# A change to a kernel

A Trainium2 kernel in raw Bass. Each change is traced through the code before it is run; then its result is given, and at the end why.

## The inputs

From the reference program:

~~~python
D_MODEL = 1024
BATCH = 1
SEQ = 1024
DEPTH = 1
N_META = 16
EPS = 1e-6
ATT_HEADS = 8
Q_LORA = 384
KV_LORA = 256
QK_NOPE = 128
QK_ROPE = 64
V_HEAD = 128
ROPE_THETA = 10000.0
ATT_WIDTH = ATT_HEADS * V_HEAD
Q_BLOCK = 128
SSM_HEADS = 16
SSM_HEAD_DIM = 64
SSM_WIDTH = SSM_HEADS * SSM_HEAD_DIM
SSM_GROUPS = 2
SSM_HEADS_PER_GROUP = SSM_HEADS // SSM_GROUPS
SSM_STATE = 128
CONV_K = 4
CHUNK = 128
CONV_DIM = SSM_WIDTH + 2 * SSM_GROUPS * SSM_STATE
MIX_WIDTH = ATT_WIDTH + SSM_WIDTH
D_FF = 4 * D_MODEL
IN_SPLITS = (Q_LORA, KV_LORA, QK_ROPE, SSM_WIDTH, CONV_DIM, SSM_HEADS)
IN_WIDTH = sum(IN_SPLITS)
IN_OFFSETS = tuple(int(v) for v in np.cumsum(IN_SPLITS)[:-1])
kernel_name = "hymba_mla_ssd_sandwich_layer"
_drawn_inputs = setup_inputs
def setup_inputs(seed: int = 0) -> dict:
    key = jax.random.key(seed)
    ks = jax.random.split(key, 24)
    f32 = jnp.float32
    def nrm(k, shape, fan_in):
        return jax.random.normal(k, shape, f32) * (fan_in ** -0.5)
    def gain(k, shape):
        return 1.0 + 0.05 * jax.random.normal(k, shape, f32)
    dt0 = jnp.exp(jax.random.uniform(ks[10], (DEPTH, SSM_HEADS), f32) * (jnp.log(0.1) - jnp.log(0.001)) + jnp.log(0.001))
    return {
        "x": jax.random.normal(ks[0], (BATCH, SEQ, D_MODEL), f32),
        "meta_tokens": jax.random.normal(ks[1], (N_META, D_MODEL), f32),
        "norm_mix_pre": gain(ks[2], (DEPTH, D_MODEL)),
        "w_in": nrm(ks[3], (DEPTH, D_MODEL, IN_WIDTH), D_MODEL),
        "q_a_norm": gain(ks[4], (DEPTH, Q_LORA)),
        "w_q_up": nrm(ks[5], (DEPTH, Q_LORA, ATT_HEADS * (QK_NOPE + QK_ROPE)), Q_LORA),
        "kv_a_norm": gain(ks[6], (DEPTH, KV_LORA)),
        "w_kv_up": nrm(ks[7], (DEPTH, KV_LORA, ATT_HEADS * (QK_NOPE + V_HEAD)), KV_LORA),
        "conv_w": nrm(ks[8], (DEPTH, CONV_K, CONV_DIM), CONV_K),
        "conv_b": 0.01 * jax.random.normal(ks[9], (DEPTH, CONV_DIM), f32),
        "dt_bias": dt0 + jnp.log(-jnp.expm1(-dt0)),
        "a_log": jnp.log(jax.random.uniform(ks[11], (DEPTH, SSM_HEADS), f32, 1.0, 16.0)),
        "d_skip": gain(ks[12], (DEPTH, SSM_HEADS)),
        "ssm_norm": gain(ks[13], (DEPTH, SSM_WIDTH)),
        "w_out": nrm(ks[14], (DEPTH, MIX_WIDTH, D_MODEL), MIX_WIDTH),
        "norm_mix_post": gain(ks[15], (DEPTH, D_MODEL)),
        "norm_mlp_pre": gain(ks[16], (DEPTH, D_MODEL)),
        "w_mlp_up": nrm(ks[17], (DEPTH, D_MODEL, D_FF), D_MODEL),
        "w_mlp_down": nrm(ks[18], (DEPTH, D_FF, D_MODEL), D_FF),
        "norm_mlp_post": gain(ks[19], (DEPTH, D_MODEL)),
    }
def setup_inputs(seed=0):
    import zlib
    import numpy as np
    out = dict(_drawn_inputs(seed))
    spreads = {}
    factors = {'q_a_norm': 8.0, 'kv_a_norm': 8.0, 'conv_b': 39.329, 'd_skip': 8.0, 'ssm_norm': 8.0}
    for name, (base, spread) in spreads.items():
        noise = np.random.default_rng([zlib.crc32(name.encode()), seed]).standard_normal(out[name].shape)
        drawn = base * np.exp(spread * noise) if base else spread * noise
        out[name] = __import__('jax').numpy.asarray(drawn.astype(out[name].dtype))
    for name, factor in factors.items():
        out[name] = (out[name] * factor).astype(out[name].dtype)
    return out
~~~

## The kernel

This version passes the check below. Parts that the changes do not touch are left out, as marked.

~~~python
import numpy as np
import concourse.bass as bass
from concourse import mybir
F32 = mybir.dt.float32
F32R = mybir.dt.float32r
BF16 = mybir.dt.bfloat16
ALU = mybir.AluOpType
ACT = mybir.ActivationFunctionType
AX = mybir.AxisListType
P = 128
D = 1024
SEQ = 1024
META = 16
POS = SEQ + META
KD = D // P
NT = SEQ // P
QL, KVL, ROPE, NOPE, VH = 384, 256, 64, 128, 128
HEADS = 8
# ... lines 19 to 21 left out
OFF_KV, OFF_KR, OFF_Z, OFF_X, OFF_DT = QL, QL + KVL, QL + KVL + ROPE, QL + KVL + ROPE + SSMW, QL + KVL + ROPE + SSMW + CONVW
SCALE = float((NOPE + ROPE) ** -0.5)
# ... lines 24 to 60 left out
def setup(nc, io):
    k = K()
    k.nc, k.io, k.sem, m = nc, io, Sems(nc), Map(nc)
# ... lines 64 to 83 left out
    k.ps = nc.alloc_psum_tensor("ps", [P, 8, 512], F32)
    dr = lambda n, s, dt: nc.dram_tensor(n, s, dt, kind="Internal").ap()
    k.d_x = dr("d_x", (SEQ, SSMW), F32)
    k.d_xm = dr("d_xm", (META, SSMW), F32)
# ... lines 88 to 95 left out
    k.d_bm = pair("d_bm", (META, GROUPS * STATE))
    k.d_qr = pair("d_qr", (HEADS * ROPE, SEQ))
# ... lines 98 to 104 left out
def by_tile(a, kk, t0=0, n=NT):
# ... lines 106 to 111 left out
def cut_block(pool, k, fam, n, width, turn=0, by_stages=0, at=None):
    pool.wait_ge(k.sem(f"{fam}_landed{n % STAGES}"), 16 * (n // STAGES + 1) + by_stages)
    src = k.stage[:, n % STAGES, 0:width]
    slot = n % RING if at is None else at
    hi, lo = k.whi[:, slot, 0:width], k.wlo[:, slot, 0:width]
    pool.tensor_tensor(hi, src, k.zero[:, 0:1].broadcast_to([P, width]), ALU.add).then_inc(k.sem(fam + "_hi"), 1)
    pool.wait_ge(k.sem(fam + "_hi"), n + 1 + turn)
    pool.tensor_tensor(lo, src, hi.bitcast(F32), ALU.subtract).then_inc(k.sem(fam + "_cut"), 1)
def cut_hi(act, k, fam, n, at=None):
    act.wait_ge(k.sem(f"{fam}_landed{n % STAGES}"), 16 * (n // STAGES + 1))
    slot = n % RING if at is None else at
    act.activation(k.whi[:, slot, :], k.stage[:, n % STAGES, :], ACT.Copy).then_inc(k.sem(fam + "_hi"), 1)
def cut_lo(dve, k, fam, n, at=None):
    slot = n % RING if at is None else at
# ... lines 126 to 132 left out
def pair_weights(sp, k, i):
    for u in range(2):
        src = k.io["w_kv_up"][0].rearrange("(k p) (g u c) -> u g p k c", p=P, g=HEADS // 2, u=2)[u]
        sp.dma_start(k.wv_f[:, :, u, :], src[i][:, :, NOPE:NOPE + VH]).then_inc(k.sem("a_v_in"), 16)
def cut_head(pool, k, h, used=None):
    for n, (src, dst, name) in enumerate(((k.wq_f, k.wq, "a_q_in"), (k.wk_f, k.wk, "a_k_in"))):
# ... lines 139 to 141 left out
        a, hi, lo = (x[:, :, :].rearrange("p a b -> p (a b)") for x in (src, *dst))
# ... lines 143 to 145 left out
def cut_pair(pool, k, i):
    pool.wait_ge(k.sem("a_v_in"), 32 * i + 32)
    a, hi, lo = (x[:, :, :, :].rearrange("p a u b -> p (a u b)") for x in (k.wv_f, *k.wv))
# ... lines 149 to 151 left out
def phase_norm(k):
    nc, sem, m, ps, io = k.nc, k.sem, k.map, k.ps, k.io
# ... lines 154 to 169 left out
    cols = [(OFF_X, 512), (OFF_X + 512, 512), (OFF_X + 1024, 512), (0, QL), (OFF_KV, KVL + ROPE), (OFF_Z, 512), (OFF_Z + 512, 512)]
    k.blocks = [win[P * kk:P * kk + P, c:c + w] for c, w in cols for kk in range(KD)]
    qr_view = wqu.rearrange("k (h c) -> k h c", h=HEADS)[:, :, NOPE:NOPE + ROPE]
# ... lines 173 to 179 left out
    with nc.Block() as block:
# ... lines 181 to 294 left out
        def _(pe):
            def turn(n):
                half, kk = n // KD, n % KD
                pe.wait_ge(sem("xn"), 2 * half + 2)
                pe.wait_ge(sem("xa"), 2 * half + 2)
                if n >= 4:
                    pe.wait_ge(sem("t_lo"), n - 3)
                for i in range(4):
                    mm = pe.transpose(ps[:, BANK[n % 4], P * i:P * i + P], xt[:, 4 * half + i, P * kk:P * kk + P], k.ident[:, :])
                mm.then_inc(sem("turned"), 1)
# ... lines 305 to 317 left out
            for n in range(4):
                turn(n)
# ... lines 320 to 323 left out
            turn(4)
            turn(5)
            for n in range(6, 2 * KD):
                turn(n)
# ... lines 328 to 354 left out
def phase_project(k):
    nc, sem, m, ps, io, hT = k.nc, k.sem, k.map, k.ps, k.io, k.hT
# ... lines 357 to 367 left out
    zs, o = m.at("zs", [P, 4, 512], F32, o)
    o_top = o
    bt = []
    for s in ("hi", "lo"):
        t, o = m.at("btok" + s, [P, NT + 1, P], F32R, o)
        bt.append(t)
    oc = k.o_work
    cqs, oc = m.at("cqs", [P, NT, QL], F32, oc)
    cks, oc = m.at("cks", [P, NT + 1, KVL + ROPE], F32, oc)
# ... lines 377 to 396 left out
    k.dend, od = m.at("dend", T9, F32, od)
# ... lines 398 to 402 left out
    rope, o = m.at("rope", [P, NT + 1, ROPE], F32, o)
# ... lines 404 to 409 left out
    k.cqT, k.ckT, k.qrT = [], [], []
    for lst, name, shape in ((k.cqT, "cqT", [P, QL // P, SEQ]), (k.ckT, "ckT", [P, KVL // P, POS])):
# ... lines 412 to 416 left out
    k.wq, k.wk, k.wv = [], [], []
# ... lines 418 to 429 left out
    for s in ("hi", "lo"):
        t, ow = m.at("wv" + s, [P, KVL // P, 2, VH], F32R, ow)
        k.wv.append(t)
    k.wv_f, ow = m.at("wv_f", [P, KVL // P, 2, VH], F32, ow)
    assert ow <= o_rope
    mt, oh = m.at("mtmp2", [P, 3, META], F32, oh)
    qro, oh = m.at("qro", [P, 2, HEADS, ROPE], F32, oh)
# ... lines 437 to 446 left out
    def chunk_used(eng, c):
        if c < 3:
            eng.wait_ge(sem("x_done"), 4 * c + 4)
        elif c == 3:
            eng.wait_ge(sem("cq_done"), NT)
        elif c == 4:
            eng.wait_ge(sem("ck_done"), NT + 1)
# ... lines 454 to 464 stand in the diff
        step, done = sem(f"qro_step{half}"), sem(f"qro_done{half}")
        a3, b3 = (s[:, 0:256].rearrange("p (t c) -> p t c", c=32) for s in (a, b))
        if t:
            eng.wait_ge(done, t)
        if t >= 2:
            eng.wait_ge(sem("qr_turned"), t - 1)
        eng.tensor_tensor(a3, x[half], cos, ALU.mult).then_inc(step, 1)
        eng.tensor_tensor(b3, x[1 - half], sin, ALU.mult).then_inc(step, 1)
        eng.wait_ge(step, 2 * t + 2)
        eng.tensor_tensor(qro[:, t % 2, :, 32 * half:32 * half + 32], a3, b3, ALU.add if half else ALU.subtract).then_inc(done, 1)
    with nc.Block() as block:
        @block.sync
        def _(sp):
# ... lines 478 to 496 left out
            for f in range(NX):
# ... lines 498 to 504 left out
                if 0 <= q < KD:
                    sent = sem(f"xt_sent{q % 2}")
                    sp.dma_start(k.d_x[:, P * q:P * q + P].rearrange("(t p) n -> p t n", p=P), xt[:, q % 2, 0:NT, :]).then_inc(sent, 16)
                    sp.dma_start(k.d_xm[:, P * q:P * q + P], xt[0:META, q % 2, NT, :]).then_inc(sent, 16)
                elif 0 <= q < NXT:
                    for i in range(2):
                        sp.dma_start(k.d_bm[i][:, P * (q - KD):P * (q - KD) + P], bt[i][0:META, NT, :].bitcast(F32)).then_inc(sem("btm_sent"), 16)
                g = f - 1 - KD
                if 0 <= g < GROUPS:
                    sp.wait_ge(sem("xt0_out"), f)
                    sp.wait_ge(sem("xt1_out"), f)
                    for i in range(2):
                        sp.dma_start(k.d_b[i][:, P * g:P * g + P].rearrange("(t p) n -> p t n", p=P),
                                     bt[i][:, 0:NT, :].bitcast(F32)).then_inc(sem("bt_sent"), 16)
# ... lines 519 to 526 left out
            for g in range(2 * NT):
# ... lines 528 to 530 left out
                sp.dma_start(by_tile(k.d_zT, 4 * c + j, 4 * half, 4), zs[:, g % 4, :].rearrange("p (t n) -> p t n", n=P)).then_inc(sem(f"z_sent{g % 4}"), 16)
# ... lines 532 to 561 left out
        def _(pe):
# ... lines 563 to 612 left out
            for t in range(NT + 1):
# ... lines 614 to 618 left out
                w = KVL + ROPE + SH
# ... lines 620 to 656 left out
            for n in range(13):
                bank = 4 + n % 4
                if n >= 4:
                    pe.wait_ge(sem("lat_lo"), n - 3)
                if n < 6:
                    pe.wait_ge(sem("cq_scaled"), NT)
                elif n < 10:
                    pe.wait_ge(sem("ck_scaled"), NT + 1)
                else:
                    pe.wait_ge(sem("kro_done"), 3)
                half = n % 2
                if n < 12:
                    for i in range(4):
# ... lines 670 to 672 left out
                        elif n < 10:
# ... lines 674 to 683 left out
            def turn_qr(t):
                for half in range(2):
                    pe.wait_ge(sem(f"qro_done{half}"), t + 1)
                if t < 2:
                    pe.wait_ge(sem("lat_lo"), 13)
                else:
                    pe.wait_ge(sem("qrT_lo"), t - 1)
# ... lines 691 to 702 stand in the diff
                    for a, b in PASSES:
# ... lines 704 to 712 stand in the diff
                act.wait_ge(sem("x_turned"), 3 * f + part + 1)
                src = ps[:, 6, :].rearrange("p (a b) -> p a b", b=P) if part == 0 else ps[0:META, 6, 0:P]
                if f < KD:
                    if part == 0 and f >= 2:
                        act.wait_ge(sem(f"xt_sent{f % 2}"), 32 * (f // 2))
                    dst = xt[:, f % 2, 0:4, :] if part == 0 else xt[0:META, f % 2, NT, :]
                    act.activation(dst, src, ACT.Copy).then_inc(sem(f"xt{part}_out"), 1)
                else:
                    if f > KD:
                        act.wait_ge(sem("btm_sent" if part == 2 else "bt_sent"), 32 * (f - KD))
                    dst = bt[0][:, 0:4, :] if part == 0 else bt[0][0:META, NT, :]
                    act.activation(dst, src, ACT.Copy).then_inc(sem("bt_hi"), 1)
                    if part == 0:
                        act.wait_ge(sem("x_turned"), 3 * f + 2)
                        act.activation(bt[0][:, 4:8, :], ps[:, 7, :].rearrange("p (a b) -> p a b", b=P), ACT.Copy).then_inc(sem("bt_hi"), 1)
# ... lines 728 to 769 left out
            for g in range(2 * NT):
# ... lines 771 to 780 left out
                if g == 14:
                    act.wait_ge(sem("p_diff"), 3)
                    act.activation(flat9(k.dend), flat9(pa), ACT.Exp).then_inc(sem("p_exp"), 1)
# ... lines 784 to 787 left out
                act.activation(zs[:, g % 4, :], ps[:, g % 4, :], ACT.Silu).then_inc(sem("zs_done"), 1)
            for n in range(13):
# ... lines 790 to 794 left out
                elif n < 10:
                    kk = (n - 6) // 2
                    act.activation(k.ckT[0][:, kk, META + c0:META + c0 + 512], src, ACT.Copy, scale=col(k, "kva", kk)).then_inc(sem("lat_hi"), 1)
                elif n < 12:
                    act.activation(k.krT[:, META + c0:META + c0 + 512], src, ACT.Copy).then_inc(sem("lat_hi"), 1)
                else:
                    act.wait_ge(sem("lat_mt"), 2)
                    act.activation(k.ckT[0][:, :, 0:META], mt[:, 0:2, :], ACT.Copy).then_inc(sem("lat_hi"), 1)
                    act.activation(k.krT[:, 0:META], mt[:, 2, :], ACT.Copy).then_inc(sem("lat_hi"), 1)
            def raw_qr(t):
                act.wait_ge(sem("qr_done"), t + 1)
# ... lines 806 to 810 left out
                act.activation(zs[:, t % 4, :], ps[:, t % 4, :], ACT.Copy).then_inc(sem("qr_raw"), 1)
# ... lines 812 to 821 left out
        def _(dve):
            dve.memset(pre[:, :, 0:4], 0.0).then_inc(sem("pad_set"), 1)
            dve.memset(ss[:, :], 1.0).then_inc(sem("stat_set"), 1)
            def out_x(f, parts):
# ... lines 826 to 830 left out
                for part in parts:
# ... lines 832 to 837 left out
                    if part < 2:
                        src = ps[:, 6 + part, :].rearrange("p (a b) -> p a b", b=P)
                        hi, lo = (x[:, 4 * part:4 * part + 4, :] for x in bt)
                    else:
                        src = ps[0:META, 6, 0:P]
                        hi, lo = (x[0:META, NT, :] for x in bt)
# ... lines 844 to 878 left out
            wd = [w[:, 0:KD, KVL + ROPE:KVL + ROPE + SH] for w in W]
# ... lines 880 to 895 left out
            for t in range(NT + 1):
                rows = P if t < NT else META
                dve.wait_ge(sem("ck_done"), t + 1)
                dve.tensor_copy(cks[0:rows, t, :], ps[0:rows, t % 4, 0:KVL + ROPE]).then_inc(sem("ck_raw"), 1)
                dve.tensor_copy(k.dt[0:rows, t, :], ps[0:rows, t % 4, KVL + ROPE:KVL + ROPE + SH]).then_inc(sem("ck_out"), 1)
# ... lines 901 to 954 left out
            dve.wait_ge(sem("kro_done"), 2)
            dve.tensor_copy(kro[:, :, ROPE:P], kro[:, :, 0:ROPE]).then_inc(sem("kro_done"), 1)
            tables(dve)
            for n in range(13):
                c0 = 512 * (n % 2)
                src = ps[:, 4 + n % 4, :]
                if n == 12:
# ... lines 962 to 967 left out
                    dve.tensor_tensor(k.ckT[1][:, :, 0:META], mt[:, 0:2, :], k.ckT[0][:, :, 0:META].bitcast(F32), ALU.subtract).then_inc(sem("lat_m"), 1)
                    low = k.krT[ROPE:P, 0:META]
                    dve.tensor_tensor(low, mt[ROPE:P, 2, :], low.bitcast(F32), ALU.subtract).then_inc(sem("lat_lo"), 1)
# ... lines 971 to 975 left out
                elif n < 10:
                    kk = (n - 6) // 2
                    hi, lo = (x[:, kk, META + c0:META + c0 + 512] for x in k.ckT)
                    w = col(k, "kva", kk)
                else:
                    hi = lo = k.krT[ROPE:P, META + c0:META + c0 + 512]
                    src, w = ps[ROPE:P, 4 + n % 4, :], 1.0
                dve.scalar_tensor_tensor(lo, src, w, hi.bitcast(F32), ALU.mult, ALU.subtract).then_inc(sem("lat_lo"), 1)
            def low_qr(t):
                dve.wait_ge(sem("qrT_hi"), t + 1)
                if t >= 2:
                    dve.wait_ge(sem(f"qr_sent{t % 2}"), 32 * (t // 2))
                dve.tensor_tensor(k.qrT[1][:, t % 2, :, :], ps[:, 4 + t % 2, :].rearrange("p (a b) -> p a b", b=P), k.qrT[0][:, t % 2, :, :].bitcast(F32),
# ... lines 989 to 997 stand in the diff
    c = k.sem(name + "_step")
    n = 4 * turn
    if turn:
        dve.wait_ge(k.sem(name + "_done"), 2 * turn)
# ... lines 1002 to 1005 left out
    dve.wait_ge(k.sem(name + "_done"), 2 * turn + 1)
# ... lines 1007 to 1014 left out
def scan_maps(k):
# ... lines 1016 to 1026 left out
    k.xh0, o = pair("xdt0_", [P, SSMW], o)
    k.es, o = m.at("es", [P, 2, 512], F32, o)
# ... lines 1029 to 1036 left out
    k.bt, o = pair("s_bt", [P, GROUPS * STATE], o)
    k.sel, o = m.at("sel", [P, 4, 2, P], F32R, o)
    k.zs, o = m.at("s_z", [P, SSMW], F32, o)
# ... lines 1040 to 1045 left out
def by_heads(a):
    return a.rearrange("p (h c) -> p h c", c=SHD)
def per_head(a, rows=P):
    return a.unsqueeze(2).broadcast_to([rows, SH, SHD])
WO_ORDER = [0, 1, 2, 3, 4, 5, 6, 7, 12, 13, 14, 15, 8, 9, 10, 11]
def phase_attend(k):
    nc, sem, m, ps, io = k.nc, k.sem, k.map, k.ps, k.io
# ... lines 1053 to 1059 left out
    for u in range(2):
        kT[u], o = pair(f"kT{u}", [P, POS], o)
        qT[u], o = pair(f"qT{u}", [P, SEQ], o)
        if u == 0:
            qr[0], o = pair("qr0", [P, SEQ], o)
            both, o = m.at("v", [P, 2, 2, NT + 1, VH], F32R, o)
# ... lines 1066 to 1073 left out
    wq, wk, wv = k.wq, k.wk, k.wv
# ... lines 1075 to 1081 left out
    TURN, OUT, PROJ = 4, 6, 7
# ... lines 1083 to 1086 left out
    def of_block(b):
        return [(i, x) for i, x in enumerate(batches) if x[0] == b]
# ... lines 1089 to 1107 stand in the diff
    AT = (0, 5, 10, 15, 20, 24, 28, NP, NP)
    VPIECES = 5
    V_AT = {3: (0, 1), 4: (2, 3), 5: (4,)}
    with nc.Block() as block:
        @block.sync
        def _(sp):
            def rotated(h, u):
                for i in range(2):
                    for c in range(2):
                        sp.dma_start(qr[u][i][ROPE * c:ROPE * c + ROPE, :].bitcast(F32),
                                     k.d_qr[i].rearrange("(h c) t -> h c t", c=ROPE)[h]).then_inc(sem("a_qr_in"), 16)
            def outputs(h, g):
                sp.wait_ge(sem("a_o_lo"), 2 * h + g + 2)
# ... lines 1121 to 1127 left out
            def store_piece(p):
                t, j = p // 4, p % 4
                for dst, (lo, hi), done, sent in ((k.d_xh, k.xp[0:2], "xp_lo", "xp_sent"), (k.d_xw, k.xp[2:4], "xp_wlo", "xp_wsent")):
                    sp.wait_ge(sem(done), p + 1)
                    for d, src in ((dst[0], hi), (dst[1], lo)):
                        sp.dma_start(d.rearrange("(t p) (j n) -> t j p n", p=P, n=256)[t, j], src[:, :].bitcast(F32)).then_inc(sem(sent), 16)
                if p + 2 < NP:
                    load_piece(p + 2)
# ... lines 1136 to 1141 stand in the diff
                    pair_weights(sp, k, pairs + 1)
                if left >= 2:
# ... lines 1144 to 1146 left out
                if left >= 1:
                    sp.wait_ge(sem("a_s"), NT * h + 1)
                    rotated(h + 1, 1 - u)
# ... lines 1150 to 1155 stand in the diff
            rotated(0, 0)
            head_weights(sp, k, 1)
            load_piece(0)
            load_piece(1)
# ... lines 1160 to 1172 stand in the diff
                sp.dma_start(k.bT[i][:, :, :].bitcast(F32), k.d_bt[i][0]).then_inc(sem("s_bT_in"), 16)
            for i in range(2):
                sp.dma_start(k.cT[i][:, :, :].bitcast(F32), k.d_ct[i][0]).then_inc(sem("s_cT_in"), 16)
            sp.wait_ge(sem("p_xw"), 1)
            sp.dma_start(k.zs[:, :].rearrange("p (k n) -> p k n", n=P), k.d_zT[0]).then_inc(sem("s_z_in"), 16)
# ... lines 1178 to 1181 left out
            for i in range(2):
                sp.dma_start(k.bt[i][:, :].bitcast(F32), rows_of(k.d_b[i], 0)).then_inc(sem("s_bt_in"), 16)
            for i in range(2):
                sp.dma_start(k.xh0[i][:, :].bitcast(F32), rows_of(k.d_xh[i], 0)).then_inc(sem("s_xh_in0"), 16)
# ... lines 1186 to 1189 left out
        def _(pool):
            def next_head(h):
                cut_head(pool, k, h, lambda n: pool.wait_ge(sem("a_proj"), PIECES * (h - 1) + (PIECES if n else 4)))
            for x in v:
                pool.memset(x[:, :, NT, :].bitcast(F32), 0.0).then_inc(sem("a_v_set"), 1)
            def weighted(p):
# ... lines 1196 to 1202 left out
                if p:
                    pool.wait_ge(sem("xp_sent"), 32 * p)
# ... lines 1205 to 1209 left out
                if p:
                    pool.wait_ge(sem("xp_wsent"), 32 * p)
                pool.tensor_tensor(four(df), four(a), by(k.dend), ALU.mult).then_inc(sem("xp_w"), 1)
# ... lines 1213 to 1216 left out
            for h in range(HEADS - 1):
# ... lines 1218 to 1221 left out
                if h % 2 == 0 and h < HEADS - 2:
                    pool.wait_ge(sem("a_vproj"), VPIECES * (h // 2) + VPIECES)
# ... lines 1224 to 1226 left out
            pool.wait_ge(sem("a_proj"), PIECES * HEADS)
            pool.wait_ge(sem("a_vproj"), VPIECES * HEADS // 2)
            for sent in ("xp_sent", "xp_wsent"):
                pool.wait_ge(sem(sent), 32 * NP)
            pool.memset(k.one[:, :], 1.0).then_inc(sem("s_one"), 1)
            pool.memset(k.sel[:, :, :, :].bitcast(F32), 0.0).then_inc(sem("s_sel0"), 1)
            pool.wait_ge(sem("s_sel0"), 1)
            pool.wait_ge(sem("s_pick"), 1)
# ... lines 1235 to 1240 stand in the diff
                                   k.heads[:, 4 * q:4 * q + 4].unsqueeze(2).broadcast_to([P, 4, P]), ALU.mult).then_inc(sem("s_run"), 1)
            pool.wait_ge(sem("a_o"), 2 * HEADS - 2)
# ... lines 1243 to 1247 left out
        @block.tensor
        def _(pe):
# ... lines 1250 to 1259 stand in the diff
                        for a, b in PASSES:
                            mm = pe.matmul(pbank, wq[a][:, kk, :], k.cqT[b][:, kk, 512 * c:512 * c + 512],
                                           start=(kk == 0 and (a, b) == (0, 0)), stop=(kk == KQ - 1 and a == 1))
                else:
                    c0, w = TC[c]
                    for kk in range(KK):
                        for a, b in PASSES:
                            mm = pe.matmul(ps[:, bank, 0:w], wk[a][:, kk, :], k.ckT[b][:, kk, c0:c0 + w],
                                           start=(kk == 0 and (a, b) == (0, 0)), stop=(kk == KK - 1 and a == 1))
                mm.then_inc(sem("a_proj"), 1)
            def values(i, n):
# ... lines 1271 to 1282 stand in the diff
                n, s0 = width(b), start(b)
                if b == 0:
                    pe.wait_ge(sem("a_qr_in"), 64 * h + 64)
                if b in NEED:
                    pe.wait_ge(sem("a_e_lo"), NE * h + NEED[b])
                if b >= 2 or not first:
# ... lines 1289 to 1292 left out
                for i, (c0, c1) in enumerate(tiles):
# ... lines 1294 to 1301 left out
                    pe.matmul(out, qT[u][0][:, q], kT[u][1][:, c0:c1], start=False, stop=False)
                    pe.matmul(out, qT[u][1][:, q], kT[u][0][:, c0:c1], start=False, stop=False)
# ... lines 1304 to 1314 stand in the diff
                        c0 = 0 if p0 + j == 0 else META + P * (p0 + j - 1)
                        mm = pe.transpose(ps[:, turn_bank(b, i), P * j:P * j + P], prob[:, b % 4, c0:c0 + P], k.ident[:, :])
                    mm.then_inc(sem("a_t"), 1)
            def weigh(h, i, u, g):
                pe.wait_ge(sem("a_t_lo"), NB * h + (first_batch[4] if g == 0 else NB))
                pe.wait_ge(sem("a_o_lo"), 2 * h + g + 1)
                if g == 0 and u == 0:
                    pe.wait_ge(sem("a_v_lo"), VPIECES * i + VPIECES)
                last = 4 * g + 3
                for j in range(-1, last + 1):
                    vt = NT if j < 0 else j
                    c0 = P * max(0, j - 4 * g)
                    for a, b in PASSES:
                        mm = pe.matmul(ps[:, OUT, c0:512], v[a][:, u, vt, :], pT[b][:, j + 1, c0:512],
                                       start=(j < 0 and (a, b) == (0, 0)), stop=(j == last and a == 1))
                mm.then_inc(sem("a_o"), 1)
            def scan_start(b):
                if b == 3:
                    pe.wait_ge(sem("s_dup"), 1)
                    pe.wait_ge(sem("a_e_lo"), NE * HEADS)
                    for j in range(2):
                        mm = pe.transpose(ps[:, PROJ, P * j:P * j + P], k.dup[:, j, :, :].rearrange("p a b -> p (a b)"), k.ident[:, :])
                    mm.then_inc(sem("s_run_turned"), 1)
                if b in (5, 6):
                    g = b - 5
                    pe.wait_ge(sem("p_xwlo"), 1)
# ... lines 1341 to 1344 left out
                    for a, b_ in PASSES:
                        mm = pe.matmul(ps[:, PROJ, :], k.bt[a][0:META, P * g:P * g + P], k.xh0[b_][0:META, 512 * g:512 * g + 512],
                                       start=(a == 0 and b_ == 0), stop=(a == 1))
                    mm.then_inc(sem("p_state"), 1)
            def late(h, i, u, more):
                for b in range(3, NT):
                    scores(h, u, b)
                    if not more:
                        scan_start(b)
# ... lines 1354 to 1359 stand in the diff
                    turn(h, b - 2)
                    for n in V_AT.get(b, ())[1:] if u == 0 else ():
                        values(i, n)
            def next_early(h, i, u):
                piece(h + 1, 1 - u, 2)
                scores(h + 1, 1 - u, 0)
                turn(h, NT - 2)
                scores(h + 1, 1 - u, 1)
                piece(h + 1, 1 - u, 3)
                turn(h, NT - 1)
                scores(h + 1, 1 - u, 2)
                piece(h + 1, 1 - u, 4)
                weigh(h, i, u, 1)
                turn(h + 1, 0)
            for n in range(PIECES):
                piece(0, 0, n, True)
            for b in range(3):
                scores(0, 0, b, True)
            turn(0, 0)
# ... lines 1379 to 1381 left out
                    next_early(2 * i + u, i, u)
            late(HEADS - 2, HEADS // 2 - 1, 0, True)
# ... lines 1384 to 1390 stand in the diff
            def high(h, b):
                for i, (_, p0, np_) in of_block(b):
# ... lines 1393 to 1399 left out
                               accum_out=sm[:, b:b + 1]).then_inc(sem("a_exp"), 1)
            def out(h, g):
# ... lines 1402 to 1410 stand in the diff
                src, dst = evac_v(n)
                act.activation(dst[0], src, ACT.Copy).then_inc(sem("a_v_hi"), 1)
            def late(h, i, u, more):
                for b in range(3, NT):
                    for n in V_AT.get(b, ())[:1] if u == 0 else ():
                        values(i, n)
                    if b in (5, 6):
                        exp(h, b)
                        if more:
                            piece(h + 1, 1 - u, b - 5)
# ... lines 1421 to 1427 left out
                    if not more:
                        scan_start(b)
            def scan_start(b):
                xwm = k.es[0:META, :, :].rearrange("p a b -> p (a b)")
# ... lines 1432 to 1437 stand in the diff
                    act.wait_ge(sem("s_st"), 1)
                    act.activation(k.sth[0][:, :], k.state[:, :], ACT.Copy).then_inc(sem("s_sthi"), 1)
            def next_early(h, u):
                piece(h + 1, 1 - u, 2)
                exp(h + 1, 0)
                high(h, NT - 2)
                piece(h + 1, 1 - u, 3)
                high(h, NT - 1)
                exp(h + 1, 1)
                piece(h + 1, 1 - u, 4)
# ... lines 1448 to 1451 left out
            for n in range(PIECES):
                piece(0, 0, n, FIRST_BANKS[n])
# ... lines 1454 to 1467 left out
        def _(dve):
            dve.memset(bias[:, 0:1], 0.0).then_inc(sem("a_o_lo"), 1)
# ... lines 1470 to 1488 left out
                                      ALU.subtract).then_inc(sem("a_t_lo"), 1)
# ... lines 1490 to 1497 stand in the diff
            def values(i, n):
                dve.wait_ge(sem("a_v_hi"), VPIECES * i + n + 1)
# ... lines 1500 to 1506 stand in the diff
                    dve.wait_ge(sem("a_proj"), PIECES * HEADS)
                    dve.wait_ge(sem("a_vproj"), VPIECES * HEADS // 2)
                    for i in range(2):
# ... lines 1510 to 1523 stand in the diff
                    dve.tensor_copy(k.state[:, 512 * g:512 * g + 512], ps[:, PROJ, :]).then_inc(sem("s_st" if g else "p_st"), 1)
# ... lines 1525 to 1527 left out
            def late(h, i, u, more):
                for b in range(3, NT):
                    if not more and b == 3:
# ... lines 1531 to 1538 left out
                    if more and b in (5, 6):
                        piece(h + 1, 1 - u, b - 5)
# ... lines 1541 to 1545 left out
                    if not more:
                        scan_start(b)
            def next_early(h, u):
                most(h + 1, 0)
                normalise(h, NT - 1)
                piece(h + 1, 1 - u, 2)
                low(h, NT - 2)
                most(h + 1, 1)
                piece(h + 1, 1 - u, 3)
# ... lines 1555 to 1558 left out
                piece(h + 1, 1 - u, 4)
# ... lines 1560 to 1562 left out
            for n in range(PIECES):
                piece(0, 0, n, FIRST_BANKS[n])
# ... lines 1565 to 1589 left out
def phase_rest(k):
    nc, sem, m, ps, io = k.nc, k.sem, k.map, k.ps, k.io
# ... lines 1592 to 1623 left out
    run, state, sth, es = k.run, k.state, k.sth, k.es
    bT, cT, bt, sel, zs, pick, one = k.bT, k.cT, k.bt, k.sel, k.zs, k.pick, k.one
    y, o = m.at("s_y", [P, 2, SSMW], F32, k.o_scan)
    xh1, o = pair("xdt1_", [P, SSMW], o)
    xh = (k.xh0, xh1)
# ... lines 1629 to 1660 left out
    dt, acum, nacum, dend, cdec = k.dt, k.acum, k.nacum, k.dend, k.cdec
    ss, v, s_, r, t_, bias = k.st
    rg = dend[:, 0, :]
    W = (k.whi, k.wlo)
    PASSES = ((0, 0), (0, 1), (1, 0))
    heads, by_head = by_heads, per_head
    half = lambda a, g: a[:, 512 * g:512 * g + 512]
# ... lines 1668 to 1686 left out
    def bank_of(n, first):
# ... lines 1688 to 1704 left out
    def table(x, c):
        return [n for n, (y, _) in enumerate(TABLES) if y is x][c]
# ... lines 1707 to 1714 left out
    def room(x, c):
        return [y[:, 2 * c:2 * c + 2, :] for y in next(b for a, b in ROOM if a is x)]
    with nc.Block() as block:
        @block.sync
        def _(sp):
# ... lines 1720 to 1727 left out
            def load_z(t):
                sp.dma_start(zs[:, :].rearrange("p (k n) -> p k n", n=P), k.d_zT[t]).then_inc(sem("s_z_in"), 16)
# ... lines 1730 to 1735 left out
            def load_bt(t):
                for i in range(2):
                    sp.dma_start(bt[i][:, :].bitcast(F32), rows(k.d_b[i], t)).then_inc(sem("s_bt_in"), 16)
# ... lines 1739 to 1763 left out
            def up_blocks(n0, n1):
                for n in range(n0, n1):
                    if n < STAGES:
                        sp.wait_ge(sem("u_cut"), 2 * RING)
                    elif n < 2 * STAGES:
# ... lines 1769 to 1887 left out
        def _(pool):
            def gate(t, g):
# ... lines 1890 to 1895 left out
                pool.tensor_tensor(part, part, half(zs, g), ALU.mult).then_inc(sem("s_gz"), 1)
# ... lines 1897 to 1933 left out
            def combined(G, dst, a, b, op, need):
                pool.wait_ge(sem("x_raw"), of_sub(G, 8, need))
                pool.tensor_tensor(raw(dst), raw(a), raw(b), op).then_inc(sem("x_raw"), 1)
# ... lines 1937 to 1982 left out
        def _(pe):
# ... lines 1984 to 2031 left out
            def update(t):
# ... lines 2033 to 2035 left out
                for g in range(GROUPS):
                    for a, b in PASSES:
                        mm = pe.matmul(ps[:, g, :], bt[a][:, P * g:P * g + P], half(xwh[b], g), start=(a == 0 and b == 0), stop=(a == 1))
# ... lines 2039 to 2137 left out
            def turn(t):
                pe.wait_ge(sem("m_hn"), t + 1)
                if t < 2:
                    pe.wait_ge(sem("m_add"), 4)
                else:
                    pe.wait_ge(sem("m_lo"), 2 * t - 2)
                for c in range(2):
                    for j in range(4):
                        kk = 4 * c + j
                        mm = pe.transpose(ps[:, TURN_BANKS[t % 2][c], P * j:P * j + P], hn[:, t % 2, P * kk:P * kk + P], k.ident[:, :])
                    mm.then_inc(sem("m_turned"), 1)
            def up_bank(g, n, first):
                j, at = place(n)
                if first and n < FT:
# ... lines 2152 to 2154 left out
                for kk in range(KD):
                    soon = first and kk < EARLY
                    if n == 0 and soon:
                        pe.wait_ge(sem("e_cut"), kk + 1)
                    elif n == 0:
                        pe.wait_ge(sem("v_cut"), RING * g + kk + 1 - EARLY)
                    for a, b in PASSES:
                        block_w = early[:, kk, a, :] if soon else W[a][:, kk, :]
                        mm = pe.matmul(ps[:, bank_of(n, first), :], block_w[:, P * j:P * j + P], HM[b][:, kk, at],
# ... lines 2164 to 2211 left out
            for i in range(2, len(UNITS)):
                mm_unit(i)
                if i in TURNS:
                    turn(TURNS[i])
# ... lines 2216 to 2218 left out
            turn(NT - 2)
            up_bank(0, 2, True)
            turn(NT - 1)
# ... lines 2222 to 2249 left out
        def _(act):
# ... lines 2251 to 2264 left out
            def expo(t, q):
# ... lines 2266 to 2268 left out
                for j in range(4):
                    mm = act.activation(es[:, q % 2, P * j:P * j + P], ps[:, SEG[q % 2], P * j:P * j + P], ACT.Exp, bias=nacum[:, t, 4 * q + j:4 * q + j + 1])
# ... lines 2271 to 2359 left out
            def high(g, n, first=False):
                j, at = place(n)
                act.wait_ge(sem("v_up"), UP * g + n + 1)
                bank = ps[:, bank_of(n, first), :]
# ... lines 2364 to 2479 left out
        def _(dve):
            def mul(t, q):
# ... lines 2482 to 2484 left out
                e = es[:, q % 2, :].rearrange("p (a b) -> p a b", b=P)
# ... lines 2486 to 2491 left out
            def skipped(t, q):
# ... lines 2493 to 2495 left out
                for e in range(2):
                    own = slice(64 * e, 64 * e + 64)
                    dst = y[own, t % 2, 2 * P * q:2 * P * q + 2 * P].rearrange("p (r l) -> p r l", l=P)
# ... lines 2499 to 2618 left out
            def step(dst, a, b, op, raw=None):
# ... lines 2620 to 2624 left out
                dve.tensor_tensor(dst, a, b, op).then_inc(sem("x_tstep"), 1)
# ... lines 2626 to 2872 left out
~~~

## The check

Each version is built for the chip and then run in the instruction-level simulator with its race detector on. The run must end, and the outputs must be finite and agree with the reference within bounds. A version can fail by a data race, a semaphore race, a deadlock, NaN or inf, wrong values, a read of memory that it has not written, or a refusal by the build. The simulator fills memory that was never written with NaN and refuses most reads of bytes that still belong to an earlier tile.

## Change 1, to the kernel above

~~~diff
--- before.py
+++ after.py
@@ -454,11 +454,11 @@
         else:
             eng.wait_ge(sem("z_done"), NT * (c - 4))
     def rotate_half(eng, t, half, a, b):
-        eng.wait_ge(sem("qr_raw"), t + 1)
+        eng.wait_ge(sem("qr_raw" if half else "qr_done"), t + 1)
         if t == 0:
             eng.wait_ge(sem("rope_in"), 16)
             eng.wait_ge(sem("kro_done"), 2)
-        q = zs[:, t % 4, :].rearrange("p (h c) -> p h c", c=ROPE)
+        q = (zs[:, t % 4, :] if half else ps[:, t % 4, :]).rearrange("p (h c) -> p h c", c=ROPE)
         x = (q[:, :, 0:32], q[:, :, 32:64])
         cos = rope[:, t, 0:32].unsqueeze(1).broadcast_to([P, HEADS, 32])
         sin = rope[:, t, 32:64].unsqueeze(1).broadcast_to([P, HEADS, 32])
@@ -691,12 +691,13 @@
                 for i in range(4):
                     mm = pe.transpose(ps[:, 4 + t % 2, P * i:P * i + P], qro[:, t % 2, 2 * i:2 * i + 2, :].rearrange("p a b -> p (a b)"), k.ident[:, :])
                 mm.then_inc(sem("qr_turned"), 1)
-            pe.wait_ge(sem("lat_lo"), 13)
+            pe.wait_ge(sem("lat_lo"), 6)
             for t in range(NT):
                 if t < 4:
                     pe.wait_ge(sem("zs_done"), 2 * NT)
                 else:
                     pe.wait_ge(sem("qr_raw"), t - 3)
+                    pe.wait_ge(sem("qro_step0"), 2 * (t - 3))
                 for kk in range(KQ):
                     if t == 0:
                         pe.wait_ge(sem("w_cut"), nb + kk + 1)
@@ -704,9 +705,10 @@
                         mm = pe.matmul(ps[:, t % 4, :], k.cqT[a][:, kk, P * t:P * t + P], W[b][:, (nb + kk) % RING, :],
                                        start=(kk == 0 and (a, b) == (0, 0)), stop=(kk == KQ - 1 and a == 1))
                 mm.then_inc(sem("qr_done"), 1)
-                if t:
-                    turn_qr(t - 1)
-            turn_qr(NT - 1)
+                if t >= 2:
+                    turn_qr(t - 2)
+            for t in (NT - 2, NT - 1):
+                turn_qr(t)
         @block.scalar
         def _(act):
             def out_x(f, part):
@@ -989,9 +991,10 @@
                                   ALU.subtract).then_inc(sem("qrT_lo"), 1)
             for t in range(NT):
                 rotate_half(dve, t, 0, ta, tb)
-                if t:
-                    low_qr(t - 1)
-            low_qr(NT - 1)
+                if t >= 2:
+                    low_qr(t - 2)
+            for t in (NT - 2, NT - 1):
+                low_qr(t)
             dve.wait_ge(sem("p_exp"), 1)
             dve.tensor_tensor(k.dend[:, :, :], k.dend[:, :, :], k.dt[:, :, :], ALU.mult).then_inc(sem("p_dtd"), 1)
 def rotate(dve, k, x1, x2, cos, sin, a, b, out1, out2, name, turn):
@@ -1089,19 +1092,23 @@
     FIRST_BANKS = (7, 6, 5, 4, 2)
     PIECE = (("q", 0), ("k", 0), ("k", 1), ("q", 1), ("k", 2))
     NEED = {0: 2, 2: 3, 4: 4, 5: 5}
+    def piece_bank(n):
+        return OUT if n == 2 else PROJ
     def turn_bank(b, i):
         return OUT if b == NT - 1 and i == NB - 1 else TURN + i % 2
-    def evacs(n, u, bank=PROJ):
+    def evacs(n, u, bank):
         pbank = ps[:, bank, :]
         kind, c = PIECE[n]
         if kind == "q":
             return [(pbank, [x[:, 512 * c:512 * c + 512] for x in qT[u]])]
         c0, w = TC[c]
         return [(ps[:, bank, 0:w], [x[:, c0:c0 + w] for x in kT[u]])]
+    def v_bank(n):
+        return (OUT, PROJ)[n % 2]
     def evac_v(n):
         if n == VPIECES - 1:
-            return ps[0:META, OUT, 0:2 * VH].rearrange("p (u c) -> p u c", u=2), [x[0:META, :, NT, :] for x in v]
-        return ps[:, OUT, :].rearrange("p (t u c) -> p t u c", t=2, u=2), [x[:, :, 2 * n:2 * n + 2, :].rearrange("p u t c -> p t u c") for x in v]
+            return ps[0:META, v_bank(n), 0:2 * VH].rearrange("p (u c) -> p u c", u=2), [x[0:META, :, NT, :] for x in v]
+        return ps[:, v_bank(n), :].rearrange("p (t u c) -> p t u c", t=2, u=2), [x[:, :, 2 * n:2 * n + 2, :].rearrange("p u t c -> p t u c") for x in v]
     PIECES = 5
     NE = PIECES
     NP = 4 * NT
@@ -1136,6 +1143,14 @@
             def pieces(h, first, last):
                 for p in list(range(AT[h], AT[h + 1]))[first:last]:
                     store_piece(p)
+            def meta_loads():
+                for sent in ("xp_sent", "xp_wsent"):
+                    sp.wait_ge(sem(sent), 32 * NP)
+                sp.wait_ge(sem("a_proj"), PIECES * HEADS)
+                sp.wait_ge(sem("a_vproj"), VPIECES * HEADS // 2)
+                sp.dma_start(k.zs[0:META, :], k.d_xm).then_inc(sem("s_start_in"), 16)
+                for i in range(2):
+                    sp.dma_start(k.bt[i][0:META, :].bitcast(F32), k.d_bm[i]).then_inc(sem("s_start_in"), 16)
             def head(h, u, left, pairs=None):
                 if pairs is not None:
                     sp.wait_ge(sem("a_v_cut"), 2 * pairs + 2)
@@ -1150,6 +1165,8 @@
                 pieces(h, 2, 3)
                 outputs(h, 0)
                 pieces(h, 3, None)
+                if left == 1:
+                    meta_loads()
                 outputs(h, 1)
             for q in range(2):
                 sp.wait_ge(sem(f"qr_sent{q}"), 32 * NT // 2)
@@ -1160,13 +1177,6 @@
             for h in range(HEADS - 2):
                 head(h, h % 2, 2, h // 2 if h % 2 == 0 else None)
             head(HEADS - 2, 0, 1)
-            for sent in ("xp_sent", "xp_wsent"):
-                sp.wait_ge(sem(sent), 32 * NP)
-            sp.wait_ge(sem("a_proj"), PIECES * HEADS)
-            sp.wait_ge(sem("a_vproj"), VPIECES * HEADS // 2)
-            sp.dma_start(k.zs[0:META, :], k.d_xm).then_inc(sem("s_start_in"), 16)
-            for i in range(2):
-                sp.dma_start(k.bt[i][0:META, :].bitcast(F32), k.d_bm[i]).then_inc(sem("s_start_in"), 16)
             for n in range(STAGES):
                 load_block(sp, k, "u", n, k.wo_blocks[n])
             for i in range(2):
@@ -1235,6 +1245,11 @@
             for e in range(2):
                 pool.tensor_tensor(k.sel[:, :, e, 64 * e:64 * e + 64], k.pick[:, :].bitcast(F32).unsqueeze(2).broadcast_to([P, 4, 64]),
                                    k.zero[:, 0:4].unsqueeze(2).broadcast_to([P, 4, 64]), ALU.add).then_inc(sem("s_sel"), 1)
+            xm, xwm = k.zs[0:META, :], k.es[0:META, :, :].rearrange("p a b -> p (a b)")
+            pool.wait_ge(sem("s_start_in"), 16 * 3)
+            pool.tensor_tensor(by_heads(xwm), by_heads(xm), per_head(k.dend[0:META, NT, :], META), ALU.mult).then_inc(sem("p_xw"), 1)
+            pool.wait_ge(sem("p_xwhi"), 1)
+            pool.tensor_tensor(k.xh0[1][0:META, :], xwm, k.xh0[0][0:META, :].bitcast(F32), ALU.subtract).then_inc(sem("p_xwlo"), 1)
             pool.wait_ge(sem("s_run_lo"), 1)
             for q in range(SH // 4):
                 pool.tensor_tensor(k.run[0][:, 4 * q:4 * q + 4, :], k.turned[:, 0, :].bitcast(F32).unsqueeze(1).broadcast_to([P, 4, P]),
@@ -1250,10 +1265,12 @@
             def piece(h, u, n, first=False):
                 if n < 2:
                     pe.wait_ge(sem("a_cut"), 4 * h + 2 + 2 * n)
-                bank = FIRST_BANKS[n] if first else PROJ
+                bank = FIRST_BANKS[n] if first else piece_bank(n)
                 pbank = ps[:, bank, :]
-                if not first:
-                    pe.wait_ge(sem("a_e_lo"), NE * h + n)
+                if not first and n == 2:
+                    pe.wait_ge(sem("a_o_lo"), 2 * h)
+                elif not first:
+                    pe.wait_ge(sem("a_e_lo"), NE * h + (2 if n == 3 else n))
                 kind, c = PIECE[n]
                 if kind == "q":
                     for kk in range(KQ):
@@ -1271,12 +1288,14 @@
                 if n == 0:
                     pe.wait_ge(sem("a_v_cut"), 2 * i + 2)
                     pe.wait_ge(sem("a_o_lo"), 4 * i + 1)
+                elif n == 1:
+                    pe.wait_ge(sem("a_e_lo"), 2 * NE * i + NE)
                 else:
-                    pe.wait_ge(sem("a_v_lo"), VPIECES * i + n)
+                    pe.wait_ge(sem("a_v_lo"), VPIECES * i + n - 1)
                 for j, c0 in [(0, 0)] if n == VPIECES - 1 else [(j, META + P * (2 * n + j)) for j in range(2)]:
                     for kk in range(KK):
                         for a, b in PASSES:
-                            mm = pe.matmul(ps[:, OUT, 2 * VH * j:2 * VH * j + 2 * VH], k.ckT[a][:, kk, c0:c0 + P], wv[b][:, kk, :, :].rearrange("p u c -> p (u c)"),
+                            mm = pe.matmul(ps[:, v_bank(n), 2 * VH * j:2 * VH * j + 2 * VH], k.ckT[a][:, kk, c0:c0 + P], wv[b][:, kk, :, :].rearrange("p u c -> p (u c)"),
                                            start=(kk == 0 and (a, b) == (0, 0)), stop=(kk == KK - 1 and a == 1))
                 mm.then_inc(sem("a_vproj"), 1)
             def scores(h, u, b, first=False):
@@ -1304,11 +1323,13 @@
                     for a in range(2):
                         mm = pe.matmul(out, qr[u][a][:, q], k.krT[:, c0:c1], start=False, stop=(a == 1))
                 mm.then_inc(sem("a_s"), 1)
-            def turn(h, b):
+            def turn(h, b, more=True):
                 pe.wait_ge(sem("a_p"), NT * h + b + 1)
                 for i, (_, p0, np_) in of_block(b):
                     if turn_bank(b, i) == OUT:
                         pe.wait_ge(sem("a_o_lo"), 2 * h + 2)
+                        if more:
+                            pe.wait_ge(sem("a_e_lo"), NE * h + NE + 3)
                     elif i >= 2:
                         pe.wait_ge(sem("a_t_lo"), NB * h + i - 1)
                     for j in range(np_):
@@ -1354,6 +1375,8 @@
                     for n in V_AT.get(b, ())[:1] if u == 0 else ():
                         values(i, n)
                     if more and b in (5, 6):
+                        if b == 5 and u == 0:
+                            pe.wait_ge(sem("a_v_lo"), VPIECES * i + 4)
                         piece(h + 1, 1 - u, b - 5)
                     if b == 6:
                         weigh(h, i, u, 0)
@@ -1384,7 +1407,7 @@
             next_early(HEADS - 2, HEADS // 2 - 1, 0)
             late(HEADS - 1, HEADS // 2 - 1, 1, False)
             for b in (NT - 2, NT - 1):
-                turn(HEADS - 1, b)
+                turn(HEADS - 1, b, False)
             weigh(HEADS - 1, HEADS // 2 - 1, 1, 1)
         @block.scalar
         def _(act):
@@ -1402,9 +1425,9 @@
                 act.wait_ge(sem("a_o"), 2 * h + g + 1)
                 act.wait_ge(sem(f"a_sent{g}"), 32 * h + 1)
                 act.activation(oT[0][:, g, :], ps[:, OUT, :], ACT.Copy).then_inc(sem("a_o_hi"), 1)
-            def piece(h, u, n, bank=PROJ):
+            def piece(h, u, n, bank=None):
                 act.wait_ge(sem("a_proj"), PIECES * h + n + 1)
-                for src, dst in evacs(n, u, bank):
+                for src, dst in evacs(n, u, piece_bank(n) if bank is None else bank):
                     act.activation(dst[0], src, ACT.Copy).then_inc(sem("a_e_hi"), 1)
             def values(i, n):
                 act.wait_ge(sem("a_vproj"), VPIECES * i + n + 1)
@@ -1432,6 +1455,7 @@
                 if b == 3:
                     act.wait_ge(sem("s_run_turned"), 1)
                     act.activation(k.turned[:, :, :].rearrange("p a b -> p (a b)"), ps[:, PROJ, 0:2 * P], ACT.Copy).then_inc(sem("s_run_hi"), 1)
+                if b == 4:
                     act.wait_ge(sem("p_xw"), 1)
                     act.activation(k.xh0[0][0:META, :], xwm, ACT.Copy).then_inc(sem("p_xwhi"), 1)
                 if b == NT - 1:
@@ -1490,8 +1514,8 @@
             def out(h, g):
                 dve.wait_ge(sem("a_o_hi"), 2 * h + g + 1)
                 dve.tensor_tensor(oT[1][:, g, :], ps[:, OUT, :], oT[0][:, g, :].bitcast(F32), ALU.subtract).then_inc(sem("a_o_lo"), 1)
-            def piece(h, u, n, bank=PROJ):
-                e = evacs(n, u, bank)
+            def piece(h, u, n, bank=None):
+                e = evacs(n, u, piece_bank(n) if bank is None else bank)
                 dve.wait_ge(sem("a_e_hi"), NE * h + n + 1)
                 for src, dst in e:
                     dve.tensor_tensor(dst[1], src, dst[0].bitcast(F32), ALU.subtract).then_inc(sem("a_e_lo"), 1)
@@ -1500,7 +1524,6 @@
                 src, dst = evac_v(n)
                 dve.tensor_tensor(dst[1], src, dst[0].bitcast(F32), ALU.subtract).then_inc(sem("a_v_lo"), 1)
             def scan_start(b):
-                xm, xwm = k.zs[0:META, :], k.es[0:META, :, :].rearrange("p a b -> p (a b)")
                 if b == 2:
                     for sent in ("xp_sent", "xp_wsent"):
                         dve.wait_ge(sem(sent), 32 * NP)
@@ -1510,14 +1533,10 @@
                         mm = dve.tensor_copy(k.dup[:, :, i, :], k.acum[:, 0:NT, :].rearrange("p (j a) b -> p j (a b)", j=2))
                     mm.then_inc(sem("s_dup"), 1)
                     dve.tensor_tensor(k.pick[:, :], k.heads[:, SH:SH + 4], k.heads[:, SH + 4:SH + 8], ALU.add).then_inc(sem("s_pick"), 1)
-                    dve.wait_ge(sem("s_start_in"), 16 * 3)
-                    dve.tensor_tensor(by_heads(xwm), by_heads(xm), per_head(k.dend[0:META, NT, :], META), ALU.mult).then_inc(sem("p_xw"), 1)
                 if b == 3:
                     dve.wait_ge(sem("s_run_hi"), 1)
                     low = k.turned[64:P, :, :]
                     dve.tensor_tensor(low, ps[64:P, PROJ, 0:2 * P].rearrange("p (a b) -> p a b", b=P), low.bitcast(F32), ALU.subtract).then_inc(sem("s_run_lo"), 1)
-                    dve.wait_ge(sem("p_xwhi"), 1)
-                    dve.tensor_tensor(k.xh0[1][0:META, :], xwm, k.xh0[0][0:META, :].bitcast(F32), ALU.subtract).then_inc(sem("p_xwlo"), 1)
                 if b in (5, 6):
                     g = b - 5
                     dve.wait_ge(sem("p_state"), g + 1)
~~~

### Trace

1. Diff, in order.
 - `rotate_half`: half 0 (DVE) waits `qr_done` and reads `ps[:, t % 4]`; half 1 keeps `qr_raw` and `zs`.
 - PE qr loop: first wait is `lat_lo` 6, adds `qro_step0` 2(t-3), `turn_qr` lags by two. DVE `low_qr` lags by two.
 - `piece_bank`: piece 2 in OUT (6), others PROJ (7). `v_bank`: even n OUT, odd PROJ.
 - SP: `meta_loads` moves into head 6, before `outputs(h, 1)`.
 - Pool takes `p_xw` and `p_xwlo` from DVE.
 - PE waits change in `piece`, `values`, `turn`, plus `a_v_lo` 5i+4 in `late`.
 - ACT moves `p_xwhi` to b == 4. ACT and DVE pieces follow the new banks.

2. Is the DVE operand legal? `x[half]` is one PSUM input, `cos` is SBUF, and the output `a3` is SBUF. One tensor input from PSUM is allowed. The multiply by `sin` has the same shape. The producer is matmul t, announced by `qr_done` t+1.

3. Can PE overwrite a bank still being read? At t=4 bank 0 is rewritten after `qr_raw` 1 (ACT copy of tile 0) and `qro_step0` 2. DVE increments `step` once per multiply, two per tile, so 2 means both reads of tile 0 ended. At t=7 the values are 4 and 6, for tile 3. The slots match.

4. Do ACT and DVE meet in one bank? `raw_qr(t)` waits `qr_done` t+1 and copies `ps[:, t % 4, :]`; DVE now waits for that same count and reads the same bank. Nothing printed separates the two reads. The Trainium skill's PSUM page counts a ScalarE read with a VectorE read in one bank and quadrant as a collision on silicon. No bytes are written by either, so a detector built on write conflicts has nothing to report; whether this one models read against read is not shown. This stays an open risk.

5. `lat_lo` 6: latents n=0..5 write `cqT`, one DVE increment each, so both halves of `cqT` are complete at 6. The qr matmuls read only `cqT` and W, and write banks 0-3 after `zs_done` 16. Banks 4-5 are first touched by `turn_qr(0)` and `turn_qr(1)`, which still wait for 13.

6. Lag of two, run by hand. PE: mm0, mm1, mm2, turn0, mm3, turn1, mm4, turn2. DVE: rot0, rot1, rot2, low0, rot3, low1. rot2 needs `qr_turned` 1, from turn0, which needs only rot0 on both halves. turn2 needs `qrT_lo` 1, from low0, after rot2. rot3 needs turn1, after mm3. End: turn6 needs `qrT_lo` 5 (low4, after rot6), turn7 needs 6 (low5, after rot7). The ACT loop at 812 to 821 is left out; its order is not shown, but a lag of one or two behind raw is served by this PE order: turn k follows mm(k+2), which needs raw only up to tile k-2. No cycle appears.

7. OUT bank. PE order for even h: values0, values1, values2, values3, values4, piece0, piece1, weigh0, piece2, turn7's last batch, weigh1.
 - values0 waits `a_o_lo` 2h+1: the initial memset plus 2h outputs. Correct.
 - values2 waits `a_v_lo` 5i+1, so values0 is out; values4 waits 5i+3, so values2 is out.
 - weigh0 waits 5i+5.
 - piece2 of h+1 waits `a_o_lo` 2h+2, which is out(h,0).
 - turn7's OUT batch waits `a_e_lo` 5h+8, that is 5(h+1)+3: piece2 evacuated.
 - weigh1 waits all of `a_t_lo`.
 Every handover has its wait.

8. PROJ bank. values1 waits 10i+5, all five pieces of head 2i, including piece4. values3 waits 5i+2, so values1 is out. piece0 at b=5, u=0 waits 5i+4, so values3 is out. piece1 waits piece0's count; piece3 waits count 2, correct because piece2 left PROJ; piece4 waits 4. For odd h, piece0 waits 5(h+1), covering piece4 of h. For h=0 the first pieces use banks 7, 6, 5, 4, 2; values1 waits 5, after them all.

9. Does turn7 deadlock? It needs DVE piece2. DVE runs `most(h+1,0)`, `normalise(h,7)`, then piece2; ACT starts `next_early` with piece2. PE issued scores0 and piece2 before turn7. The final `turn(HEADS - 1, b, False)` skips the wait for a nonexistent head. piece2 also needs out(h,0); ACT runs piece2 at the start of `next_early`, so an ACT out(h,0) must sit in `late`. DVE's place is in left-out lines.

10. Moved loads. `meta_loads` waits `xp_sent` 1024; head 6 stores pieces 28..31 in `pieces(h, 3, None)` and before, so SP has issued them all. `a_proj` 40 comes from piece4 of head 7, in PE's `next_early(6)`; its rotary load and weights precede in SP order. Nothing PE needs for it is in `outputs(6, 1)`. Lost ordering: `a_o_lo` 15. Do `k.zs` and `k.bt` alias anything weigh(6,1) still reads? `k.sel` lies between them in `scan_maps` and Pool clears it under the same four waits without `a_o_lo` 15, so at least the middle of that range is free.

11. Pool takeover. It has waited `xp_sent`, `xp_wsent`, `a_proj`, `a_vproj` before writing `es`, the same set as DVE had. `s_start_in` 48 is the full total of three DMAs. All operands are SBUF. Pool, ACT b == 4, Pool, then PE b == 5 is acyclic: Pool's `s_pick` comes from DVE's b == 2 part, and `s_run_lo` is awaited afterwards.

12. Removed implication: `p_xwlo` used to follow `s_run_lo` on DVE, so PE's state matmul into PROJ was held behind DVE's read of `ps[64:P, PROJ]`. Is it still? Pool's `p_xwlo` needs ACT's `p_xwhi`, placed in ACT's `scan_start(4)`, at the end of iteration 4. If ACT's exp(7,4) comes before it, as that loop's form suggests, it needs DVE's `most(7,4)`, issued after DVE's `scan_start(3)` on a strict FIFO engine. That would order the read. The exp call is in lines left out, and PE's lines 1341 to 1344 are too. Moving ACT's part to b == 4 supports this path; with b == 3 it would have been absent.

13. PE's `k.bt[a][0:META]` read stays ordered through `p_xwlo`, `p_xw` and `s_start_in` 48. SP's later overwrite of `k.zs` waits `p_xw`, now signalled by the reader on Pool.

14. Weighing: no certain fault appears. The riskiest ordering is PE's state matmul over DVE's read of PROJ, closed most likely by the chain in step 12. The riskiest access is the paired ACT and DVE read in step 4, where no line separates them; if the detector counts reads against reads, that fails first as a bank conflict. PE's overwrite there is closed by `qro_step0`. The forecast is a pass, with a bank or data race as the main alternative.

Verdict before the run: it passes the check (chance of passing: 69 in 100).

### Result

The version failed with a data race.

~~~text
PsumBankConflict: PSUM bank conflict (core 0): DVE READ(ps) and the earlier Activation READ(ps) both use PSUM bank 0, partitions 0-31, and nothing orders them: the earlier instruction is Activation instruction #162 and engine DVE is only synchronized with Activation instructions through #161.
Prior Instruction I-3519 : ACT Activation wait:S[z_sent0]>=64 out=[dt.float32@zs_666_set:[[2048, 128], [1, 512]]] in=[dt.float32@ps_set:[[4096, 128], [1, 512]], 0, 1, 0] func=ActivationFunctionType.Copy  update:S[qr_raw]++1
Current Instruction I-3917 : DVE TensorTensor wait:S[kro_done]>=2 out=[dt.float32@rot_a_672_set:[[288, 128], [1, 256]]] in=[dt.float32@ps_set:[[4096, 128], [64, 8], [1, 32]], dt.float32@rope_688_set:[[576, 128], [0, 8], [1, 32]]] op=AluOpType.mult  update:S[qro_step0]++1
~~~

## Trying a fix

Step 4 found this. The earlier read, updating `qr_raw`, is ACT's copy from `ps`; the current one, updating `qro_step0`, is half 0's multiply on DVE, both in bank 0. The changed `qr_done` wait leaves them unordered; waiting for `qr_raw` at t + 1 orders every tile's pair.

~~~diff
--- before.py
+++ after.py
@@ -455,5 +455,5 @@
             eng.wait_ge(sem("z_done"), NT * (c - 4))
     def rotate_half(eng, t, half, a, b):
-        eng.wait_ge(sem("qr_raw" if half else "qr_done"), t + 1)
+        eng.wait_ge(sem("qr_raw"), t + 1)
         if t == 0:
             eng.wait_ge(sem("rope_in"), 16)
~~~

DVE reads tile t's bank only after ACT's copy of it, and the direct PSUM read stays. PE's `qro_step0` wait still guards the bank's reuse. The wait needs no ACT work beyond what half 1 already needs, so it adds no likely cycle. The main remaining risk is a fault hidden so far in the attention phase: Pool's earlier use of `es`, the moved loads, or the PROJ read of step 12. Chance of passing: 72 in 100.

The patched version passed the check.

The run confirms that waiting for `qr_raw` orders the two readers and that no hidden fault in the attention phase fails the check; the patched version was not run on a chip. The patch cures the fault. It gives up half 0's start on `qr_done`, beside ACT's copy. Its direct read from `ps` stays. PE's reuse of the bank is held behind that read by the `qro_step0` wait, and also by `turn_qr(t - 3)`, which PE runs before matmul t and which waits for `qro_done0` at t - 2.

## Why change 1 failed

The deciding rule is in the Trainium skill's "PSUM — Partial Sum Buffer": two engines may not use one bank and quadrant at once, reads against reads included. Before the change half 0 took its data from `zs` in SBUF, after ACT's copy, so ACT alone read these banks. That page measured ScalarE and VectorE reads colliding on trn2, with wrong data returned, so on a chip the copy and the multiply can get wrong data when the two overlap.

The trace in hindsight. Step 4 found the exact pair and then left it open. It argued that "a detector built on write conflicts has nothing to report", and granted that the checker's handling of reads was not shown, although the same step cited the page that counts reads against reads as a collision. Both waits were known and nothing stood between them. That was enough to make this the finding.

Step 14 named this the riskiest access but still forecast a pass. Its remark that PE's overwrite is "closed by `qro_step0`" answers another question than the unordered pair.

Step 3 misstates a number: at t=7 the wait is `qro_step0` 2(7-3) = 8, not 6. DVE counts two per tile, so 6 would cover only tiles 0 to 2, and 8 is what covers tile 3. Its conclusion that the slots match still holds. The orders left open in steps 9 and 12 produced no failure in the patched version.

To carry over. When a change lets a second engine read a PSUM bank directly, look for a wait between its reads and every other engine's reads of that bank and quadrant, not only for waits around writes; the same producer's count releases two readers but does not order them against each other.
